# A change to a kernel

A Trainium2 kernel in raw Bass. Each change is traced through the code before it is run; then its result is given, and at the end why.

## The inputs

From the reference program:

~~~python
D_MODEL = 1024
BATCH = 1
SEQ = 256
DEPTH = 1
CTX_LEN = 256
GRID_W = 64
D_MIX = D_MODEL
RW_WIDTH = D_MIX // 2
RW_HEAD = 64
RW_HEADS = RW_WIDTH // RW_HEAD
DECAY_LORA = 64
AAA_LORA = 64
MLA_WIDTH = D_MIX - RW_WIDTH
MLA_HEADS = 8
QK_NOPE = 64
QK_ROPE = 32
QK_DIM = QK_NOPE + QK_ROPE
V_HEAD = MLA_WIDTH // MLA_HEADS
Q_LORA = 384
KV_LORA = 256
AXIS_DIM = QK_ROPE // 2
ROPE_THETA = 10000.0
Q_BLOCK = 128
NORM_EPS = 1e-6
LNX_EPS = 64e-5
ATTN_SCALE = QK_DIM ** -0.5
N_SHIFT = 3 * RW_WIDTH + 2 * DECAY_LORA + 2 * AAA_LORA
MLA_LAT = Q_LORA + KV_LORA + QK_ROPE
D_IN = N_SHIFT + RW_WIDTH + MLA_LAT + MLA_WIDTH
SPLITS = (N_SHIFT, N_SHIFT + RW_WIDTH, N_SHIFT + RW_WIDTH + MLA_LAT)
DEPTH_2 = 2
CHUNK = 64
N_META = 16
N_HEADS = 8
N_KV_HEADS = 2
HEAD_DIM = 128
KV_GROUP = N_HEADS // N_KV_HEADS
ATTN_WIDTH = N_HEADS * HEAD_DIM
IDX_HEADS = 8
IDX_DIM = 64
TOPK_MAX = 256
Q_BLOCK_2 = 64
RNN_WIDTH = D_MODEL
RNN_BLOCKS = 8
RNN_BLOCK_DIM = RNN_WIDTH // RNN_BLOCKS
def setup_inputs(seed=0):
    out = dict(first_inputs(seed))
    for name, value in second_inputs(seed + 1).items():
        if name != "x":
            out[name + "_2"] = value
    return out
def setup_inputs(seed=0):
    import zlib
    import numpy as np
    out = dict(_drawn_inputs(seed))
    spreads = {}
    factors = {'rw_w2': 7.85,
     'rw_a0': 3.393,
     'rw_kk': 3.256,
     'rw_ka': 3.158,
     'rw_lnx_g': 2.97,
     'rw_lnx_b': 4.525,
     'mla_q_norm_g': 8.0,
     'mla_kv_norm_g': 5.397,
     'mix_norm_g_2': 2.793,
     'q_norm_g_2': 8.0,
     'k_norm_g_2': 8.0,
     'rnn_ba_2': 8.0,
     'rnn_bx_2': 8.0,
     'conv_dw_b_2': 4.258,
     'conv_ln_g_2': 6.856,
     'conv_ln_b_2': 6.216,
     'ffn_norm_g_2': 4.344}
    for name, (base, spread) in spreads.items():
        noise = np.random.default_rng([zlib.crc32(name.encode()), seed]).standard_normal(out[name].shape)
        drawn = base * np.exp(spread * noise) if base else spread * noise
        out[name] = jnp.asarray(drawn.astype(out[name].dtype))
    for name, factor in factors.items():
        out[name] = (out[name] * factor).astype(out[name].dtype)
    return out
~~~

## The kernel

This version passes the check below. Parts that the changes do not touch are left out, as marked.

~~~python
from contextlib import ExitStack
import numpy as np
import concourse.bass as bass
from concourse import mybir
F32 = mybir.dt.float32
ALU = mybir.AluOpType
ACT = mybir.ActivationFunctionType
AX_X = mybir.AxisListType.X
P = 128
D = 1024
KD = D // P
TX = 256
T1 = 2 * TX
META = 16
T2 = TX + META
EPS = 1e-6
LNX_EPS = 64e-5
CH = 64
NCH = T1 // CH
MLA_SCALE = 96 ** -0.5
DECAY = float(np.exp(-0.5))
ATT_SCALE = P ** -0.5
IDX_SCALE = 512 ** -0.5
TOPK = 64
BIG = 1e30
TAKEN = -3e38
LAYERS = 2
FT = 22
RING = 4
SLOT = 2048
ARENA = 39168
ADA, WIN, LORA, UQ, UKV, WO1, N1 = 0, 12, 26, 27, 29, 30, 34
(QI_S, KW_S, Q_S, K_S, V_S, XR_S, CV_S, GA_S, YG_S, GT_S, OR_S, OA_S, OC_S, WO_S, FF_S, DN_S, N2) = (
    0, 2, 3, 7, 8, 9, 13, 21, 22, 26, 38, 42, 46, 50, 54, 76, 87)
QI_M, KI_M, WI_M, Q_M, K_M, V_M, XR_M, CV_M, GA_M, YG_M, GT_M, END_M = (
    0, 4, 5, 6, 14, 16, 19, 27, 43, 59, 67, 91)
QT = [(0, META), (META, P), (META + P, P)]
KT = [(0, P), (P, P), (2 * P, T2 - 2 * P)]
# ... lines 39 to 47 left out
def total(spec):
    return sum(n for _, n in spec)
def place(spec, name):
    at = 0
    for known, n in spec:
        if known == name:
            return at, n
        at += n
    raise KeyError(name)
def over(ap, n):
    return ap.unsqueeze(1).broadcast_to((ap.shape[0], n, ap.shape[1]))
def along(ap, n):
    return ap.unsqueeze(2).broadcast_to((ap.shape[0], ap.shape[1], n))
def build(nc, x_h, const0_h, const1_h, const2_h, param1_h, param2_h, meta_h, w1_h, w2_h, out_h):
    with ExitStack() as ctx:
        def sb(name, shape):
            return ctx.enter_context(nc.sbuf_tensor(name, shape, F32))
        def sem(name):
            return ctx.enter_context(nc.semaphore(name))
        PS = ctx.enter_context(nc.psum_tensor("PS", [P, 8, 512], F32))
# ... lines 68 to 71 left out
        H = sb("H", [P, KD, T2])
        smalls = sb("smalls", [P, 640])
        arena = sb("arena", [P, ARENA])
        def shaped(v, *shape):
            if len(shape) == 1:
                return v
            names = "abcde"[:len(shape)]
            return v.rearrange(f"p ({' '.join(names)}) -> p {' '.join(names)}",
                               **{names[i]: shape[i] for i in range(len(shape))})
        def cut(base, *shape):
            n = int(np.prod(shape))
            assert base + n <= ARENA, (base, n)
            return shaped(arena[:, base:base + n], *shape)
        def small(base, *shape):
            n = int(np.prod(shape))
            assert base + n <= 640, (base, n)
            return shaped(smalls[:, base:base + n], *shape)
        def const(buffer, spec, name, *shape):
            at, n = place(spec, name)
            return shaped(buffer[:, at:at + n], *(shape or (n,)))
# ... lines 92 to 103 left out
        XT = cut(0, KD, T1)
        KK = XT[:, :, 0:TX]
        REST = cut(4096, 11, TX)
        KVL = cut(6912, 3, T1)
        HT = cut(8448, KD, T1)
        SQ1 = cut(12544, KD, T1)
        USH = cut(16640, 14, T1)
        SH = cut(8448, 14, T1)
        BON = cut(8448 + 12 * T1, 4, TX)
        KDS = cut(15616, 4, TX)
        BKF = cut(16640, 2, 4, NCH, 2, CH)
        ARF = cut(24832, 2, 4, NCH, 2, CH)
        YF = cut(8448, 2, 4, T1)
        TA, TB, TC = (cut(33024 + i * 2048, 4, T1) for i in range(3))
        QM, KM, VM = cut(24832, 8, TX), cut(26880, 8, T1), cut(30976, 4, 512)
        PM, PTM = cut(33024, 2, 512), cut(34048, 2, 4, TX)
        MT1, MT2, LSQ = cut(36096, 3, 512), cut(37632, 1, 512)[:, 0, :], cut(28928, 3, T1)
        BKS, ARS, BKN = cut(33024, 8, 128), cut(34048, 8, 2, CH), cut(35072, 8, 128)
        UV, MM = cut(36096, 8, 2, CH), cut(37120, 8, 2, 2, CH)
        lent = ring[:, :, :].rearrange("p a b -> p (a b)")
        def lend(i, *shape):
            return shaped(lent[:, 512 * i:512 * i + int(np.prod(shape))], *shape)
        XT8, XL, Z, W, Y = lend(0, 8, P), lend(2, 2, 8, P), lend(6, 8, P), lend(8, 8, P), lend(10, 8, P)
        ST, VS = lend(12, 8, P), lend(14, 8, 2, CH)
        RH = cut(15616, 8, CH)
        SC, MOD, G1 = small(0, KD, 2), small(16, 24, 2), small(64, KD, 2)
        C0, KA1, PC, TOT = small(80, 14), small(96, 4), small(100, 2, 4, NCH), small(164, 4, NCH)
        PCS, MNEG, MSUM, MRS = small(196, 8), small(204, 16), small(220, 16), small(236, 16)
# ... lines 132 to 136 left out
        NT = cut(0, KD, T2)
        AT = cut(0, KD, T2)
# ... lines 139 to 143 left out
        XR = cut(7024, KD, T2 + 3)
        YG = cut(9224, KD, T2)
        CVA = cut(11400, KD, T2 + 30)
        CVG = cut(13816, KD, T2)
        GT = cut(15992, 24, T2)
        FA = cut(15992, FT, T2)
        ISC = cut(22520, 2, T2)
        BI = cut(23064, 2, T2)
        SB = cut(23608, 4, T2)
        PT = cut(24696, 3, 8, T2)
        U4, RG, IG = cut(31224, KD, T2), cut(33400, KD, T2), cut(35576, KD, T2)
        TQ = cut(37752, 4, T2)
        SQ2, RS2 = cut(24696, KD, T2), cut(26872, KD, T2)
        RL = cut(29048, 4, T2)
        MG = RG
        MTB = IG
        SG = cut(22520, 2, T2)
        WI, M8 = small(0, 2, 8), small(16, 8)
        NM, SM, RSM = small(24, 4), small(28, 4), small(32, 4)
        CF, NCF, L1, L2, L3, L4 = (small(40 + 8 * i, 8) for i in range(6))
        EPSB = small(96, 1)
        CSQ = cut(11400, KD, T2)
# ... lines 166 to 188 left out
        STEP_NAMES = (
# ... lines 190 to 198 left out
        def weights(n, *shape):
            return shaped(ring[:, n % RING, 0:int(np.prod(shape))], *shape)
        def slot_wait(pe, n):
            pe.wait_ge(slot_in[n % RING], 16 * (n // RING + 1))
        def halves(h):
            return slice(64 * h, 64 * h + 64)
        def by_chunk(ap):
            return ap.rearrange("p c (n t) -> p (c n) t", t=CH)
        def slots_of(ap, s):
            return ap[:, :, :, s, :].rearrange("p c n t -> p (c n) t")
        def two(ap):
            return ap.rearrange("p c (b t) -> p (c b) t", b=2)
        WIN_TILES = []
# ... lines 212 to 222 left out
        def keep_mla(act, j):
            act.wait_ge(mpt_made, j + 1)
            h, t = divmod(j, 2)
            if h >= 2 and t == 0:
                act.wait_ge(mo_made, h - 1)
            nc.scalar.activation(PTM[:, h % 2, :, P * t:P * t + P],
                                 PS[:, 6 + j % 2, :].rearrange("p (s q) -> p s q", s=4),
                                 ACT.Copy).then_inc(mpt_kept, 1)
        def mla_out(dve, h):
            dve.wait_ge(mo_made, h + 1)
            o = REST[halves(h % 2), 7 + h // 2, :]
            nc.vector.tensor_tensor(o, o, PS[halves(h % 2), h % 2, 0:TX], ALU.mult).then_inc(mo_kept, 1)
        KSQ, RSK = cut(30136, 2, T2), cut(30680, 2, T2)
        consts2_in, block1_over = sem("consts2_in"), sem("block1_over")
        layer_done, layer_go, out_in = sem("layer_done"), sem("layer_go"), sem("out_in")
        LAYER_NAMES = (
# ... lines 239 to 245 left out
        L = dict(zip(LAYER_NAMES, zeroed))
        lw = zeroed[len(L):len(L) + RING]
        assert len(lw) == RING
        ALL_L = list(L.values()) + lw
        def lslot(n, *shape):
            return shaped(ring[:, n % RING, :], *shape)
        def lslot_wait(pe, n):
            pe.wait_ge(lw[n % RING], 16 * (n // RING + 1))
# ... lines 254 to 274 left out
        def tensor_layers(pe):
            mm = nc.tensor.matmul
            NW = slice(0, T2)
            def sum_tiles(src, bank, n, done):
                for k in range(n):
                    last = mm(PS[:, bank, NW], ones, src[:, k, :], start=k == 0, stop=k == n - 1)
                last.then_inc(done, 1)
            def norm_sums(nth):
                for k in range(KD):
                    pe.wait_ge(L["sq"], KD * nth + k + 1)
                    last = mm(PS[:, 4, NW], ones, SQ2[:, k, :], start=k == 0, stop=k == KD - 1)
                last.then_inc(L["sums"], 1)
            def project(n, m):
                lslot_wait(pe, n)
                for f in range(2):
                    if m + f >= 4:
                        pe.wait_ge(L["kept"], m + f - 3)
                    for k in range(KD):
                        if m + f == 0:
                            pe.wait_ge(L["normed"], k + 1)
                        last = mm(PS[:, (m + f) % 4, NW], lslot(n, KD, 256)[:, k, P * f:P * f + P], NT[:, k, :],
                                  start=k == 0, stop=k == KD - 1)
                    last.then_inc(L["made"], 1)
                pe.drain().then_inc(L["slot_used"], 1)
            pe.wait_ge(consts2_in, 32)
            with pe.Fori(0, LAYERS) as l:
                norm_sums(0)
                for i in range(2):
                    project(QI_S + i, QI_M + 2 * i)
                lslot_wait(pe, KW_S)
                w = lslot(KW_S, KD, 256)
                pe.wait_ge(L["kept"], KI_M - 3)
                for h in range(2):
                    for k in range(KD):
                        last = mm(PS[halves(h), KI_M % 4, NW], w[:, k, 0:64], NT[:, k, :], start=k == 0, stop=k == KD - 1)
                last.then_inc(L["made"], 1)
                pe.wait_ge(L["kept"], WI_M - 3)
                for t in range(2):
                    for k in range(KD):
                        last = mm(PS[:, WI_M % 4, 8 * t:8 * t + 8], NT[:, k, META + P * t:META + P * t + P],
                                  w[:, k, 64:72], start=k == 0, stop=k == KD - 1)
                last.then_inc(L["made"], 1)
                pe.drain().then_inc(L["slot_used"], 1)
                for i in range(4):
                    project(Q_S + i, Q_M + 2 * i)
                for j in range(4):
                    last = mm(PS[:, 4 + j, NW], perm64, QIb[:, j, :], start=True, stop=True)
                last.then_inc(L["iswap"], 1)
                project(K_S, K_M)
                lslot_wait(pe, V_S)
                for t, (first, rows) in enumerate(KT):
                    m = V_M + t
                    pe.wait_ge(L["kept"], m - 3)
                    for k in range(KD):
                        last = mm(PS[0:rows, m % 4, 0:256], NT[:, k, first:first + rows],
                                  lslot(V_S, KD, 256)[:, k, :], start=k == 0, stop=k == KD - 1)
                    last.then_inc(L["made"], 1)
                pe.drain().then_inc(L["slot_used"], 1)
                pe.wait_ge(L["iroped"], 1)
                mm(PS[:, 4, NW], perm64, KIb, start=True, stop=True).then_inc(L["iswap2"], 1)
                pe.wait_ge(L["qk_sq"], 1)
                pe.wait_ge(L["iroped"], 2)
                for i in range(4):
                    if i < 3:
                        if i:
                            pe.wait_ge(L["qk_read"], i)
                        for j in range(4 if i < 2 else 2):
                            last = mm(PS[:, 4 + j, NW], ones, SQ2[:, 4 * i + j, :] if i < 2 else KSQ[:, j, :],
                                      start=True, stop=True)
                        last.then_inc(L["qk_sums"], 1)
                    project(XR_S + i, XR_M + 2 * i)
                for i in range(8):
                    if i < 3:
                        if i == 0:
                            pe.wait_ge(L["qk_normed"], 1)
                        else:
                            pe.wait_ge(L["swap_used"], i)
                        for j in range(4 if i < 2 else 2):
                            last = mm(PS[:, 4 + j, NW], perm128, Qb[:, 4 * i + j, :] if i < 2 else Kb[:, j, :],
                                      start=True, stop=True)
                        last.then_inc(L["swapped"], 1)
                    elif i < 7:
                        t, g = divmod(i - 3, 2)
                        if i == 3:
                            pe.wait_ge(L["swap_used"], 3)
                        else:
                            pe.wait_ge(L["relu"], i - 3)
                        for j in range(4):
                            h = 4 * g + j
                            last = mm(PS[:, 4 + j, NW], QIb[halves(h % 2), h // 2, META + P * t:META + P * t + P],
                                      KIb[halves(h % 2), :], start=True, stop=True)
                        last.then_inc(L["logits"], 1)
                    project(CV_S + i, CV_M + 2 * i)
                lslot_wait(pe, GA_S)
                pe.wait_ge(L["u4"], 1)
                for i in range(16):
                    m = GA_M + i
                    pe.wait_ge(L["kept"], m - 3)
                    last = mm(PS[:, m % 4, NW], lslot(GA_S, 16, P)[:, i, :], U4[:, i % 8, :], start=True, stop=True)
                    last.then_inc(L["made"], 1)
                pe.drain().then_inc(L["slot_used"], 1)
                for i in range(4):
                    project(YG_S + i, YG_M + 2 * i)
                pe.wait_ge(L["relu"], 4)
                for r in range(6):
                    t, g = divmod(r, 2)
                    first, rows = QT[t]
                    if r:
                        pe.wait_ge(L["pt_kept"], r)
                    for j in range(4):
                        last = mm(PS[0:rows, 4 + j, NW], Qb[:, 4 * g + j, first:first + rows], Kb[:, g, :],
                                  start=True, stop=True)
                    last.then_inc(L["scores"], 1)
                    for i in range(2):
                        project(GT_S + 2 * r + i, GT_M + 4 * r + 2 * i)
                    pe.wait_ge(L["prob"], r + 1)
                    for j in range(4):
                        for s, (at, n) in enumerate(KT):
                            last = nc.tensor.transpose(PS[0:n, 4 + j, P * s:P * s + rows], SB[0:rows, j, at:at + n],
                                                       ident[0:rows, 0:rows])
                    last.then_inc(L["pt_made"], 1)
                pe.wait_ge(L["pt_kept"], 6)
                for g in range(2):
                    if g:
                        pe.wait_ge(L["o_kept"], 4)
                    for j in range(4):
                        for s, (at, n) in enumerate(KT):
                            last = mm(PS[:, 4 + j, NW], Vb[0:n, s, P * g:P * g + P], PT[0:n, s, 4 * g + j, :],
                                      start=s == 0, stop=s == 2)
                        last.then_inc(L["o_made"], 1)
                pe.wait_ge(L["kept"], END_M)
                pe.wait_ge(L["rnn_over"], 1)
                for i in range(32):
                    b, f = divmod(i, 8)
                    if i == 4:
                        pe.wait_ge(L["o_kept"], 8)
                        pe.wait_ge(L["conv_sum_in"], 1)
                        sum_tiles(CVG, 4, KD, L["conv_sum"])
                    if i == 8:
                        pe.wait_ge(L["conv_sq"], 1)
                        sum_tiles(CSQ, 5, KD, L["conv_sq_sum"])
                    if i == 16:
                        pe.wait_ge(L["conv_out"], 1)
                    if i == 24:
                        pe.wait_ge(L["merged"], 1)
                    src = (YG, AT, CVG, MG)[b]
                    n = OR_S + i // 2
                    if i % 2 == 0:
                        lslot_wait(pe, n)
                    if i >= 4:
                        pe.wait_ge(L["br_kept"], i - 3)
                    for k in range(KD):
                        last = mm(PS[:, i % 4, NW], lslot(n, KD, 256)[:, k, P * (i % 2):P * (i % 2) + P],
                                  src[:, k, :], start=k == 0, stop=k == KD - 1)
                    last.then_inc(L["br_made"], 1)
                    if i % 2:
                        pe.drain().then_inc(L["slot_used"], 1)
                norm_sums(1)
                for i in range(FT):
                    n = FF_S + 2 * (i // 2)
                    f = i % 2
                    if f == 0:
                        lslot_wait(pe, n)
                        lslot_wait(pe, n + 1)
                    if i >= 2:
                        pe.wait_ge(L["gate_kept"], i - 1)
                    for k in range(KD):
                        if i == 0:
                            pe.wait_ge(L["normed"], KD + k + 1)
                        last = mm(PS[:, f, NW], lslot(n, KD, 256)[:, k, P * f:P * f + P], NT[:, k, :],
                                  start=k == 0, stop=k == KD - 1)
                    last.then_inc(L["gate_made"], 1)
                    if i >= 2:
                        pe.wait_ge(L["up_kept"], i - 1)
                    for k in range(KD):
                        last = mm(PS[:, 2 + f, NW], lslot(n + 1, KD, 256)[:, k, P * f:P * f + P], NT[:, k, :],
                                  start=k == 0, stop=k == KD - 1)
                    last.then_inc(L["up_made"], 1)
                    if f:
                        pe.drain().then_inc(L["slot_used"], 2)
                pe.wait_ge(L["gate_kept"], FT)
                pe.wait_ge(L["up_kept"], FT)
                for i in range(FT // 2):
                    lslot_wait(pe, DN_S + i)
                    w = lslot(DN_S + i, 2, D)
                    for k in range(2):
                        for f in range(KD):
                            last = mm(PS[:, f, NW], w[:, k, P * f:P * f + P], FA[:, 2 * i + k, :],
                                      start=i == 0 and k == 0, stop=i == FT // 2 - 1 and k == 1)
                    last.then_inc(L["slot_used"], 1)
                pe.drain().then_inc(L["down_made"], 1)
                pe.sem_inc(layer_done, 1)
                pe.wait_ge(layer_go, l + 1)
        def scalar_layers(act):
            a = nc.scalar.activation
            NW = slice(0, T2)
            def keep(m, out, func, src=None, **more):
                act.wait_ge(L["made"], m + 1)
                a(out, PS[:, m % 4, 0:T2] if src is None else src, func, **more).then_inc(L["kept"], 1)
            def inverse_root(out, sums, n, done):
                a(out, sums, ACT.Ln, bias=EPSB, scale=1.0 / n)
                nc.scalar.drain()
                a(out, out, ACT.Exp, scale=-0.5).then_inc(done, 1)
            act.wait_ge(block1_over, 1)
            act.wait_ge(consts2_in, 32)
            with act.Fori(0, LAYERS) as l:
                for k in range(KD):
                    a(SQ2[:, k, :], H[:, k, :], ACT.Square).then_inc(L["sq"], 1)
                act.wait_ge(L["params"], 16)
                a(L1, q2["lam"], ACT.Abs)
                nc.scalar.drain()
                a(L1, L1, ACT.Exp, scale=-1.0).then_inc(L["lam_exp"], 1)
                act.wait_ge(L["lam_one"], 1)
                a(L2, L3, ACT.Ln).then_inc(L["lam_ln"], 1)
                act.wait_ge(L["sums"], 1)
                inverse_root(RS2[:, 0, :], PS[:, 4, NW], D, L["root"])
                for i in range(4):
                    keep(QI_M + i, QIb[:, i, :], ACT.Copy)
                keep(KI_M, KIb, ACT.Copy)
                keep(WI_M, WI.rearrange("p t h -> p (t h)"), ACT.Copy, src=PS[:, WI_M % 4, 0:16])
                for i in range(8):
                    keep(Q_M + i, Qb[:, i, :], ACT.Copy)
                for i in range(2):
                    keep(K_M + i, Kb[:, i, :], ACT.Copy)
                nc.scalar.drain()
                act.wait_ge(L["normed"], KD)
                a(KSQ, Kb, ACT.Square)
                a(SQ2, Qb, ACT.Square).then_inc(L["qk_sq"], 1)
                for t, (_, rows) in enumerate(KT):
                    keep(V_M + t, Vb[0:rows, t, :], ACT.Copy, src=PS[0:rows, (V_M + t) % 4, 0:256])
                for i in range(8):
                    keep(XR_M + i, XR[:, i, 3:], ACT.Copy)
                    if i % 2 and i < 6:
                        b = i // 2
                        act.wait_ge(L["qk_sums"], b + 1)
                        a(RS2[:, 4 * b:4 * b + 4, :] if b < 2 else RSK, PS[:, 4:8 if b < 2 else 6, NW], ACT.Ln,
                          bias=EPSB, scale=1.0 / P).then_inc(L["qk_read"], 1)
                    if i == 5:
                        nc.scalar.drain()
                        a(RS2, RS2, ACT.Exp, scale=-0.5)
                        a(RSK, RSK, ACT.Exp, scale=-0.5).then_inc(L["qk_root"], 1)
                for i in range(8):
                    if 3 <= i < 7:
                        act.wait_ge(L["logits"], i - 2)
                        if i > 3:
                            act.wait_ge(L["relu_used"], i - 3)
                        a(RL, PS[:, 4:8, 0:T2], ACT.Relu).then_inc(L["relu"], 1)
                    for f in range(2):
                        m = CV_M + 2 * i + f
                        c = 2 * (i // 2) + f
                        if i % 2 == 0:
                            keep(m, CVA[:, c, 30:], ACT.Copy)
                        else:
                            keep(m, CVG[:, c, :], ACT.Sigmoid)
                for i in range(8):
                    keep(GA_M + i, RG[:, i, :], ACT.Sigmoid, bias=q2["ba"][:, i:i + 1])
                for i in range(8):
                    keep(GA_M + 8 + i, IG[:, i, :], ACT.Sigmoid, bias=q2["bx"][:, i:i + 1])
                act.wait_ge(L["qk_sums"], 3)
                act.wait_ge(L["coef"], 1)
                nc.scalar.drain()
                for i in range(8):
                    a(SQ2[:, i, :], RG[:, i, :], ACT.Exp, scale=NCF[:, i:i + 1])
                for i in range(8):
                    last = a(RG[:, i, :], RG[:, i, :], ACT.Tanh, scale=CF[:, i:i + 1])
                last.then_inc(L["decays"], 1)
                for i in range(8):
                    keep(YG_M + i, YG[:, i, :], ACT.Gelu_apprx_tanh)
                    if i == 3:
                        act.wait_ge(L["sq_in"], 1)
                        a(U4, U4, ACT.Sqrt).then_inc(L["b_root"], 1)
                for r in range(6):
                    t, g = divmod(r, 2)
                    first, rows = QT[t]
                    act.wait_ge(L["max"], r + 1)
                    for j in range(4):
                        last = a(SB[0:rows, j, :], SB[0:rows, j, :], ACT.Exp, bias=NM[0:rows, j:j + 1],
                                 accum_out=SM[0:rows, j:j + 1])
                    last.then_inc(L["exp"], 1)
                    for i in range(4):
                        keep(GT_M + 4 * r + i, GT[:, 4 * r + i, :], ACT.Sigmoid)
                    act.wait_ge(L["pt_made"], r + 1)
                    for j in range(4):
                        h = 4 * g + j
                        a(PT[:, 0:2, h, first:first + rows],
                          PS[:, 4 + j, 0:256].rearrange("p (s q) -> p s q", s=2)[:, :, 0:rows], ACT.Copy)
                        n = KT[2][1]
                        last = a(PT[0:n, 2, h, first:first + rows], PS[0:n, 4 + j, 256:256 + rows], ACT.Copy)
                    last.then_inc(L["pt_kept"], 1)
                for h in range(8):
                    act.wait_ge(L["o_made"], h + 1)
                    a(AT[:, h, :], PS[:, 4 + h % 4, 0:T2], ACT.Copy).then_inc(L["o_kept"], 1)
                act.wait_ge(L["conv_cent"], 1)
                a(CSQ, CVG, ACT.Square).then_inc(L["conv_sq"], 1)
                act.wait_ge(L["conv_sq_sum"], 1)
                inverse_root(TQ[:, 0, :], PS[:, 5, NW], D, L["conv_root"])
                act.wait_ge(L["conv_normed"], 1)
                for i in range(8):
                    last = a(CVG[:, i, :], CVG[:, i, :], ACT.Silu, bias=q2["ln_b"][:, i:i + 1],
                             scale=q2["ln_g"][:, i:i + 1])
                last.then_inc(L["conv_out"], 1)
                for k in range(KD):
                    act.wait_ge(L["br_kept"], 25 + k)
                    a(SQ2[:, k, :], H[:, k, :], ACT.Square).then_inc(L["sq"], 1)
                act.wait_ge(L["sums"], 2)
                inverse_root(RS2[:, 0, :], PS[:, 4, NW], D, L["root"])
                for i in range(FT):
                    act.wait_ge(L["gate_made"], i + 1)
                    if i >= 2:
                        act.wait_ge(L["up_kept"], i - 1)
                    a(SG[:, i % 2, :], PS[:, i % 2, 0:T2], ACT.Silu).then_inc(L["gate_kept"], 1)
                act.sem_inc(layer_done, 1)
                act.wait_ge(layer_go, l + 1)
        def vector_layers(dve):
            v = nc.vector
            tt, ts, stt = v.tensor_tensor, v.tensor_scalar, v.scalar_tensor_tensor
            dr = v.drain
            NW = slice(0, T2)
            def norm_model(gain, nth):
                dve.wait_ge(L["root"], nth)
                for k in range(KD):
                    stt(NT[:, k, :], H[:, k, :], gain[:, k:k + 1], RS2[:, 0, :], ALU.mult, ALU.mult
                        ).then_inc(L["normed"], 1)
            def conv_start(c):
                dve.wait_ge(L["kept"], CV_M + 4 * (c // 2) + 2 + c % 2 + 1)
                tt(CVA[:, c, 30:], CVA[:, c, 30:], CVG[:, c, :], ALU.mult)
                dr()
                ts(CVG[:, c, :], CVA[:, c, 0:T2], dw_w[:, c, 0:1], q2["dw_b"][:, c:c + 1], ALU.mult, ALU.add)
                dr()
            def conv_taps(c, lo, hi):
                for j in range(lo, hi):
                    stt(CVG[:, c, :], CVA[:, c, j:j + T2], dw_w[:, c, j:j + 1], CVG[:, c, :], ALU.mult, ALU.add)
                    dr()
            dve.wait_ge(consts2_in, 32)
            with dve.Fori(0, LAYERS) as l:
                v.memset(CVA[:, :, 0:30], 0.0)
                v.memset(XR[:, :, 0:3], 0.0)
                dve.wait_ge(L["lam_exp"], 1)
                ts(L3, L1, 1.0, None, ALU.add)
                v.memset(EPSB, EPS)
                dve.drain().then_inc(L["lam_one"], 1)
                dve.wait_ge(L["lam_ln"], 1)
                ts(L3, L3, -1.0, None, ALU.add)
                dr()
                ts(L4, L3, 0.0, None, ALU.is_equal)
                ts(L3, L3, 1e-30, None, ALU.max)
                dr()
                v.reciprocal(L3, L3)
                tt(L2, L2, L1, ALU.mult)
                tt(L4, L4, L1, ALU.mult)
                dr()
                tt(L2, L2, L3, ALU.mult)
                dr()
                tt(L2, L2, L4, ALU.add)
                ts(L3, q2["lam"], -1.0, 0.0, ALU.mult, ALU.max)
                dr()
                tt(L2, L2, L3, ALU.add)
                dr()
                ts(NCF, L2, -8.0, None, ALU.mult)
                ts(CF, L2, 8.0, None, ALU.mult).then_inc(L["coef"], 1)
                norm_model(q2["mix_g"], 1)
                dve.wait_ge(L["iswap"], 1)
                tt(TQ, PS[:, 4:8, NW], over(sini, 4), ALU.mult)
                tt(QIb, QIb, over(cosi, 4), ALU.mult)
                dr()
                tt(QIb, QIb, TQ, ALU.add).then_inc(L["iroped"], 1)
                dr()
                ts(WI, WI, IDX_SCALE, None, ALU.mult)
                dve.wait_ge(L["iswap2"], 1)
                tt(TQ[:, 0, :], PS[:, 4, NW], sini, ALU.mult)
                tt(KIb, KIb, cosi, ALU.mult)
                dr()
                tt(KIb, KIb, TQ[:, 0, :], ALU.add).then_inc(L["iroped"], 1)
                dve.wait_ge(L["qk_root"], 1)
                stt(Qb, Qb, q2["q_g"], RS2, ALU.mult, ALU.mult)
                stt(Kb, Kb, q2["k_g"], RSK, ALU.mult, ALU.mult).then_inc(L["qk_normed"], 1)
                for c in range(8):
                    dve.wait_ge(L["kept"], XR_M + c + 1)
                    ts(U4[:, c, :], XR[:, c, 0:T2], conv_w[:, c, 0:1], q2["conv_b"][:, c:c + 1], ALU.mult, ALU.add)
                for b in range(3):
                    dve.wait_ge(L["swapped"], b + 1)
                    n = 4 if b < 2 else 2
                    to = Qb[:, 4 * b:4 * b + 4, :] if b < 2 else Kb
                    tt(TQ[:, 0:n, :], PS[:, 4:4 + n, NW], over(sina, n), ALU.mult)
                    tt(to, to, over(cosa, n), ALU.mult)
                    dr()
                    tt(to, to, TQ[:, 0:n, :], ALU.add).then_inc(L["swap_used"], 1)
                    for c in range(8):
                        last = stt(U4[:, c, :], XR[:, c, b + 1:b + 1 + T2], conv_w[:, c, b + 1:b + 2], U4[:, c, :],
                                   ALU.mult, ALU.add)
                    if b < 2:
                        dr()
                last.then_inc(L["u4"], 1)
                v.tensor_copy(ISC, adm[:, 1:3, :])
                dr()
                for i in range(4):
                    t, g = divmod(i, 2)
                    dve.wait_ge(L["relu"], i + 1)
                    for j in range(4):
                        h = 4 * g + j
                        last = stt(ISC[:, t, :], RL[:, j, :], WI[:, t, h:h + 1], ISC[:, t, :], ALU.mult, ALU.add)
                        if j < 3:
                            dr()
                    last.then_inc(L["relu_used"], 1)
                    dr()
                for t in range(2):
                    for _ in range(TOPK // 8):
                        v.max(M8, ISC[:, t, :])
                        dr()
                        v.match_replace(ISC[:, t, :], M8, ISC[:, t, :], TAKEN)
                        dr()
                    ts(BI[:, t, :], ISC[:, t, :], TAKEN / 2, -BIG, ALU.is_gt, ALU.mult)
                dve.wait_ge(L["decays"], 1)
                tt(IG, IG, U4, ALU.mult)
                dr()
                tt(U4, SQ2, SQ2, ALU.mult)
                dr()
                stt(U4, U4, 1.0, RG, ALU.add, ALU.mult).then_inc(L["sq_in"], 1)
                dve.wait_ge(L["b_root"], 1)
                tt(IG, IG, U4, ALU.mult)
                dr()
                for c in range(8):
                    v.tensor_tensor_scan(U4[:, c, :], SQ2[:, c, :], IG[:, c, :], 0.0, ALU.mult, ALU.add)
                for c in range(2):
                    conv_start(c)
                    conv_taps(c, 1, 31)
                dve.wait_ge(L["kept"], YG_M + 8)
                tt(YG, YG, U4, ALU.mult).then_inc(L["rnn_over"], 1)
                for r in range(6):
                    t, g = divmod(r, 2)
                    first, rows = QT[t]
                    bias = adm[0:rows, 0, :] if t == 0 else BI[:, t - 1, :]
                    dve.wait_ge(L["scores"], r + 1)
                    if r:
                        dve.wait_ge(L["pt_made"], r)
                    s = SB[0:rows]
                    stt(s, PS[0:rows, 4:8, NW], ATT_SCALE, over(bias, 4), ALU.mult, ALU.add)
                    dr()
                    v.tensor_reduce(NM[0:rows], s, axis=AX_X, op=ALU.max, negate=True).then_inc(L["max"], 1)
                    conv_start(2 + r)
                    conv_taps(2 + r, 1, 12)
                    dve.wait_ge(L["exp"], r + 1)
                    v.reciprocal(RSM[0:rows], SM[0:rows])
                    dr()
                    tt(s, s, along(RSM[0:rows], T2), ALU.mult).then_inc(L["prob"], 1)
                    conv_taps(2 + r, 12, 31)
                dve.sem_inc(L["conv_sum_in"], 1)
                vector_branches(dve)
                dve.wait_ge(layer_go, l + 1)
        def vector_branches(dve):
            v = nc.vector
            tt, ts, stt = v.tensor_tensor, v.tensor_scalar, v.scalar_tensor_tensor
            dr = v.drain
            NW = slice(0, T2)
            for i in range(32):
                b, f = divmod(i, 8)
                if i == 4:
                    dve.wait_ge(L["conv_sum"], 1)
                    stt(CVG, over(PS[:, 4, NW], 8), -1.0 / D, CVG, ALU.mult, ALU.add).then_inc(L["conv_cent"], 1)
                if i == 9:
                    dve.wait_ge(L["conv_root"], 1)
                    tt(CVG, CVG, over(TQ[:, 0, :], 8), ALU.mult).then_inc(L["conv_normed"], 1)
                dve.wait_ge(L["br_made"], i + 1)
                made = PS[:, i % 4, NW]
                if b == 0:
                    tt(MG[:, f, :], made, GT[:, 8 + f, :], ALU.mult).then_inc(L["br_kept"], 1)
                elif b < 3:
                    gate = GT[:, (0 if b == 1 else 16) + f, :]
                    tt(MTB[:, f, :], made, gate, ALU.mult).then_inc(L["br_kept"], 1)
                    dr()
                    last = tt(MG[:, f, :], MG[:, f, :], MTB[:, f, :], ALU.add)
                    if i == 23:
                        last.then_inc(L["merged"], 1)
                else:
                    tt(H[:, f, :], H[:, f, :], made, ALU.add).then_inc(L["br_kept"], 1)
            dr()
            dve.wait_ge(L["root"], 2)
            for k in range(KD):
                stt(NT[:, k, :], H[:, k, :], q2["ffn_g"][:, k:k + 1], RS2[:, 0, :], ALU.mult, ALU.mult
                    ).then_inc(L["normed"], 1)
            for i in range(FT):
                dve.wait_ge(L["up_made"], i + 1)
                dve.wait_ge(L["gate_kept"], i + 1)
                tt(FA[:, i, :], PS[:, 2 + i % 2, NW], SG[:, i % 2, :], ALU.mult).then_inc(L["up_kept"], 1)
            dve.wait_ge(L["down_made"], 1)
            tt(H[:, :, :], H[:, :, :], PS[:, :, NW], ALU.add)
            dr()
            dve.sem_inc(layer_done, 1)
        def chunk_of(d, emit, s):
            return s + 4 * emit if d == 0 else s * -1 + (4 * emit + 3)
        def quads(d):
            return range(4 * d, 4 * d + 4)
        def q4(bank):
            return bank.rearrange("p (q x) -> p q x", q=4)
        def tensor_steps(pe):
            mm, tr = nc.tensor.matmul, nc.tensor.transpose
            for emit in range(2):
                with pe.Fori(0, 4) as s:
                    for d in range(2):
                        S, b = step_sems[d], 4 * d
                        pe.wait_ge(S["bkv_in"], 1)
                        pe.wait_ge(S["ar_in"], 1)
                        for q in quads(d):
                            c = slice(P * (q % 4), P * (q % 4) + P)
                            for h in range(2):
                                last = mm(PS[:, b + h, c], BKS[halves(h), q, :],
                                          ARS[halves(h), q, :, :].rearrange("p s t -> p (s t)"), start=True, stop=True)
                        last.then_inc(S["m_made"], 1)
                        for q in quads(d):
                            c = slice(P * (q % 4), P * (q % 4) + P)
                            tr(PS[:, b + 2, c], BKS[:, q, :], ident)
                            last = tr(PS[:, b + 3, c], VS[:, q, :, :].rearrange("p s t -> p (s t)"), ident)
                        last.then_inc(S["t_made"], 1)
                    for d in range(2):
                        S, b = step_sems[d], 4 * d
                        pe.wait_ge(S["m_kept"], 1)
                        for q in quads(d):
                            last = tr(PS[:, b, P * (q % 4):P * (q % 4) + P], Y[:, q, :], ident)
                        last.then_inc(S["xt_made"], 1)
                    for l in range(1, 6):
                        for d in range(2):
                            S, b = step_sems[d], 4 * d
                            pe.wait_ge(S["off"], l)
                            pe.wait_ge(S["z_ready"], l)
                            if l == 1:
                                pe.wait_ge(S["xt_kept"], 1)
                            for q in quads(d):
                                last = mm(PS[:, b, P * (q % 4):P * (q % 4) + P], XL[:, l % 2, q, :], Z[:, q, :],
                                          start=True, stop=True)
                            last.then_inc(S["y_made"], 1)
                            if l == 1:
                                pe.wait_ge(S["t_kept"], 1)
                            for q in quads(d):
                                last = tr(PS[:, b + 2, P * (q % 4):P * (q % 4) + P], Z[:, q, :], ident)
                            last.then_inc(S["w_made"], 1)
                        for d in range(2):
                            S, b = step_sems[d], 4 * d
                            pe.wait_ge(S["y_kept"], l)
                            pe.wait_ge(S["w_kept"], l)
                            for q in quads(d):
# ... lines 815 to 1002 left out
        def _(pe):
# ... lines 1004 to 1023 left out
            for n in range(WIN, LORA):
                slot_wait(pe, n)
                for f in range(2):
                    rows, width, dst, _ = WIN_TILES[m - 24]
                    pe.wait_ge(tile_kept, m - 3)
                    lo = T1 - width
                    out = PS[:, m % 4, 0:width] if rows == P else PS[64:96, m % 4, 0:width]
                    for k in range(KD):
                        last = mm(out, weights(n, KD, 256)[:, k, P * f:P * f + rows], HT[:, k, lo:T1],
# ... lines 1033 to 1141 left out
            for n in range(WO1, N1):
                slot_wait(pe, n)
                for f in range(2):
# ... lines 1145 to 1147 left out
                    for k in range(KD):
                        rhs = REST[:, k, :] if k < 4 else REST[:, 7 + k - 4, :]
                        last = mm(PS[:, i % 4, 0:TX], weights(n, KD, 256)[:, k, P * f:P * f + P], rhs,
                                  start=k == 0, stop=k == KD - 1)
# ... lines 1152 to 1158 left out
        def _(act):
            a = nc.scalar.activation
            act.wait_ge(params_in, 16)
            a(SC[:, :, :], c_in.rearrange("p (k c) -> p k c", c=2), ACT.Sigmoid).then_inc(c_sig, 1)
            act.wait_ge(x_in, 16)
            a(SQ1[:, :, :], XT, ACT.Square).then_inc(sq_ready, 1)
# ... lines 1165 to 1169 left out
            for i, (rows, width, dst, func) in enumerate(WIN_TILES):
                m = 24 + i
                act.wait_ge(tile_made, m + 1)
                src = PS[:, m % 4, 0:width] if rows == P else PS[64:96, m % 4, 0:width]
                a(dst, src, func).then_inc(tile_kept, 1)
            nc.scalar.drain()
# ... lines 1176 to 1203 left out
            for d in range(2):
                act.wait_ge(lora_made, d + 1)
                act.wait_ge(dir_ready, d + 1)
                for c in range(4):
                    a(TA[:, c, :], PS[:, 4 + c, :], ACT.Sigmoid, bias=w0[:, d, c:c + 1])
                    last = a(TC[:, c, :], PS[:, c, :], ACT.Sigmoid, bias=a0[:, d, c:c + 1])
                last.then_inc(gates_ready, 1)
                act.wait_ge(logs_ready, d + 1)
# ... lines 1212 to 1225 left out
        def _(pool):
            pool_steps(pool)
        @block.vector
        def _(dve):
# ... lines 1230 to 1326 left out
            for d in range(2):
# ... lines 1328 to 1340 left out
                dve.wait_ge(exps_ready, d + 1)
                end = CH - 1 if d == 0 else 0
                v.tensor_copy(PC[:, d], ARF[:, d, :, :, 1, end])
                dr()
# ... lines 1345 to 1357 left out
                if d == 0:
                    v.tensor_copy(KDS, TC[:, :, TX:T1])
                else:
                    tt(KDS, KDS, TC[:, :, TX:T1], ALU.add)
                for h in range(2):
# ... lines 1363 to 1408 left out
def layout_constants():
    i = np.arange(P)
    r64 = i % 64
    def swap(width):
        m = np.zeros((P, P), np.float32)
        half = width // 2
        for o in range(P):
            first = o % width < half
            m[o + half if first else o - half, o] = -1.0 if first else 1.0
        return m
    t = {"ident": np.eye(P), "ones": np.ones((P, P))}
# ... lines 1420 to 1434 left out
    t["restart"] = np.tile(np.arange(T1) % CH != 0, (P, 1))
# ... lines 1436 to 1447 left out
def columns(a):
    a = np.asarray(a)
    return a.reshape(-1, P).T
def slots(w):
    return w.reshape(KD, P, -1, 256).transpose(2, 1, 0, 3).reshape(-1, P, SLOT)
def padded(a):
    out = np.zeros((P, SLOT), a.dtype)
    out[:, :a.shape[1]] = a
    return out[None]
# ... lines 1457 to 1494 left out
def kernel(**inputs):
# ... lines 1496 to 1510 left out
    args = [nc.dram_tensor(n, a.shape, mybir.dt.from_np(a.dtype), kind="ExternalInput").ap()
            for n, a in arrays.items()]
    args.append(nc.dram_tensor("out_dram", (P, KD, TX), F32, kind="ExternalOutput").ap())
# ... lines 1514 to 1518 left out
~~~

## The check

Each version is built for the chip and then run in the instruction-level simulator with its race detector on. The run must end, and the outputs must be finite and agree with the reference within bounds. A version can fail by a data race, a semaphore race, a deadlock, NaN or inf, wrong values, a read of memory that it has not written, or a refusal by the build. The simulator fills memory that was never written with NaN and refuses most reads of bytes that still belong to an earlier tile.

## Change 1, to the kernel above

~~~diff
--- before.py
+++ after.py
@@ -385,14 +385,14 @@
                         last = mm(PS[0:rows, 4 + j, NW], Qb[:, 4 * g + j, first:first + rows], Kb[:, g, :],
                                   start=True, stop=True)
                     last.then_inc(L["scores"], 1)
-                    for i in range(2):
-                        project(GT_S + 2 * r + i, GT_M + 4 * r + 2 * i)
+                    project(GT_S + 2 * r, GT_M + 4 * r)
                     pe.wait_ge(L["prob"], r + 1)
                     for j in range(4):
                         for s, (at, n) in enumerate(KT):
                             last = nc.tensor.transpose(PS[0:n, 4 + j, P * s:P * s + rows], SB[0:rows, j, at:at + n],
                                                        ident[0:rows, 0:rows])
                     last.then_inc(L["pt_made"], 1)
+                    project(GT_S + 2 * r + 1, GT_M + 4 * r + 2)
                 pe.wait_ge(L["pt_kept"], 6)
                 for g in range(2):
                     if g:
@@ -551,7 +551,7 @@
                         last = a(SB[0:rows, j, :], SB[0:rows, j, :], ACT.Exp, bias=NM[0:rows, j:j + 1],
                                  accum_out=SM[0:rows, j:j + 1])
                     last.then_inc(L["exp"], 1)
-                    for i in range(4):
+                    for i in range(2):
                         keep(GT_M + 4 * r + i, GT[:, 4 * r + i, :], ACT.Sigmoid)
                     act.wait_ge(L["pt_made"], r + 1)
                     for j in range(4):
@@ -561,6 +561,8 @@
                         n = KT[2][1]
                         last = a(PT[0:n, 2, h, first:first + rows], PS[0:n, 4 + j, 256:256 + rows], ACT.Copy)
                     last.then_inc(L["pt_kept"], 1)
+                    for i in range(2, 4):
+                        keep(GT_M + 4 * r + i, GT[:, 4 * r + i, :], ACT.Sigmoid)
                 for h in range(8):
                     act.wait_ge(L["o_made"], h + 1)
                     a(AT[:, h, :], PS[:, 4 + h % 4, 0:T2], ACT.Copy).then_inc(L["o_kept"], 1)
@@ -677,6 +679,10 @@
                             dr()
                     last.then_inc(L["relu_used"], 1)
                     dr()
+                    if i < 3:
+                        if i % 2 == 0:
+                            conv_start(i // 2)
+                        conv_taps(i // 2, 16 if i == 1 else 1, 31 if i == 1 else 16)
                 for t in range(2):
                     for _ in range(TOPK // 8):
                         v.max(M8, ISC[:, t, :])
@@ -684,6 +690,7 @@
                         v.match_replace(ISC[:, t, :], M8, ISC[:, t, :], TAKEN)
                         dr()
                     ts(BI[:, t, :], ISC[:, t, :], TAKEN / 2, -BIG, ALU.is_gt, ALU.mult)
+                conv_taps(1, 16, 31)
                 dve.wait_ge(L["decays"], 1)
                 tt(IG, IG, U4, ALU.mult)
                 dr()
@@ -695,9 +702,7 @@
                 dr()
                 for c in range(8):
                     v.tensor_tensor_scan(U4[:, c, :], SQ2[:, c, :], IG[:, c, :], 0.0, ALU.mult, ALU.add)
-                for c in range(2):
-                    conv_start(c)
-                    conv_taps(c, 1, 31)
+                dr()
                 dve.wait_ge(L["kept"], YG_M + 8)
                 tt(YG, YG, U4, ALU.mult).then_inc(L["rnn_over"], 1)
                 for r in range(6):
@@ -712,12 +717,12 @@
                     dr()
                     v.tensor_reduce(NM[0:rows], s, axis=AX_X, op=ALU.max, negate=True).then_inc(L["max"], 1)
                     conv_start(2 + r)
-                    conv_taps(2 + r, 1, 12)
+                    conv_taps(2 + r, 1, 4)
                     dve.wait_ge(L["exp"], r + 1)
                     v.reciprocal(RSM[0:rows], SM[0:rows])
                     dr()
                     tt(s, s, along(RSM[0:rows], T2), ALU.mult).then_inc(L["prob"], 1)
-                    conv_taps(2 + r, 12, 31)
+                    conv_taps(2 + r, 4, 31)
                 dve.sem_inc(L["conv_sum_in"], 1)
                 vector_branches(dve)
                 dve.wait_ge(layer_go, l + 1)
~~~

### Trace

1. The diff, hunk by hunk.
 - PE attention loop: `project(GT_S + 2 * r, GT_M + 4 * r)` stays ahead of the `prob` wait. `project(GT_S + 2 * r + 1, GT_M + 4 * r + 2)` moves behind `pt_made`. Touches banks 0-3, ring slots, `made`, `kept`, `slot_used`.
 - ACT: keeps 0, 1 stay before the `pt_made` wait, and keeps 2, 3 move behind the `pt_kept` increment. Touches GT, `kept`.
 - DVE index loop: convolution channels 0 and 1 are started and partly run inside the `relu` loop. Touches CVA, CVG, `kept`.
 - DVE after the top-k: `conv_taps(1, 16, 31)`.
 - DVE after the scans: the old loop for channels 0, 1 becomes one `dr()`.
 - DVE attention loop: the tap split moves from 12 to 4.

2. PE and ACT, wait by wait. GT_M is 67. At r=0, PE issues scores, then project m=67, 68, with waits `kept` >= 64 and 65. ACT has done all YG keeps up to m=66, so `kept` reaches 67. After `max` >= 1, ACT runs Exp, then keeps 67 and 68, so `kept` is 69. PE waits `prob` >= 1, transposes and raises `pt_made` to 1, then projects m=69, 70 with waits `kept` >= 66 and 67.
 Could ACT wait for a product that PE has not issued? Before `pt_made`, ACT needs `made` only up to 69, which the first project supplies. Keeps 69 and 70 need `made` 70 and 71, which PE produces without needing `pt_kept`. At r=1, PE waits `pt_kept` >= 1, raised by ACT before those keeps. No cycle appears.

3. A middle trip, r=3: the first project has m=79, 80 with waits 76 and 77; the second has m=81, 82 with waits 78 and 79. ACT had reached 79 at the end of r=2 and reaches 81 before `pt_made` >= 4. The last trip, r=5: second project m=89, 90 waits 86 and 87; ACT keeps 89, 90 bring `kept` to 91, which is END_M, so `pe.wait_ge(L["kept"], END_M)` is met. The range of GT indices is 4r to 4r+3, hence 0 to 23, complete.

4. Ring order: slots are used as GT_S+2r, then GT_S+2r+1, the same sequence as before, each with `lslot_wait` and one `slot_used` increment on a drain. The loading side, in the left-out `sync_layers`, sees the same order of releases, and no new PE wait sits between two of them except `prob`, which does not depend on the second project. `prob` r+1 needs `exp` r+1, and ACT reaches that after the keeps of trip r-1, whose products PE has already issued.

5. PSUM. The projects write banks m%4, that is 0-3; scores and transposes write banks 4-7 through `4 + j`. Can the second project write a bank ACT is still reading? m=69 goes to bank 1, last used by m=65; `kept` >= 66 covers it. m=70 goes to bank 2, last used by 66; `kept` >= 67 covers it. In banks 4-7 the next scores wait `pt_kept` >= r, which sits on the last of ACT's copies. Transposes overwrite scores only after `prob`, which DVE issues after its drained read of `PS[0:rows, 4:8, NW]`. No bank is shared by two engines unordered.

6. NT and AT are both `cut(0, KD, T2)`. The second project at r=5 now reads NT later; does ACT write AT before that read ends? ACT first does `keep(GT_M + 23, ...)`, waiting `made` >= 91, raised by the final matmul of that project, and then waits `o_made`. The Trainium skill's tensor-engine page states that matmuls start and complete in program order, so both waits cover the NT reads.

7. PT spans 24696 to 31224 and covers SQ2, RS2, RL, KSQ and RSK. ACT first writes PT after `pt_made` >= 1, behind `prob` 1, behind the DVE scans that read SQ2 and the RL readers. The moved convolution reads none of that range: CVA is 11400 to 13816 and CVG 13816 to 15992. GT, 15992 to 22520, begins where CVG ends.

8. DVE index loop. At i=0 come `conv_start(0)` and taps 1-15; at i=1 taps 16-30 of channel 0; at i=2 `conv_start(1)` and taps 1-15; after the top-k, taps 16-30 of channel 1. Every tap from 1 to 30 runs once per channel, with tap 0 in `conv_start`, in the same order of addition.
 Does the wait cover the data? `conv_start(0)` waits `kept` >= 27+0+2+0+1 = 30; CVA[0] is m=27 and CVG[0] is m=29, raising `kept` to 30. `conv_start(1)` waits 31; CVA[1] is m=28 and CVG[1] m=30. Both are ordered by the wait. Only ACT increments `kept`, so no other increment can meet it.

9. Can these waits stall the `relu` handshake? ACT issues the first Relu at its i=3, after keeps for i=0..2, so `kept` is already 33. DVE raises `relu_used` on the last stt of each trip before any convolution work, so ACT's `relu_used` >= 1, 2, 3 at i=4, 5, 6 is met without the convolution. PE's first two `relu` waits are likewise unaffected. The handshake holds.

10. The convolution on channels 0 and 1 now overlaps ACT writing CVA channels 4-7 and CVG channels 2-7. Tap j=30 reads CVA columns 30 to 301 of a 302-column row, so it stays inside channel c. CVA[1] ends at 604, where channel 2 starts; CVG[1] ends at 544 of its base, where channel 2 starts. The zero pad `CVA[:, :, 0:30]` was written by DVE at the head of the layer and many drains precede. `dw_w` and `q2["dw_b"]`: their definitions are in the left-out part. In the old order only waits on `relu`, `decays`, `b_root` and `kept` stood between the new place and the old one, and ACT's sole printed input wait is `params` >= 16, which reaches DVE through `lam_exp`, well before the loop. The moved read keeps that chain.

11. DVE hazards at the seams. `last.then_inc(relu_used)` is followed by `dr()`, then the convolution, each op drained; ISC accumulation resumes after that. `ts(BI...)` is followed by taps that drain, and BI is first read at r=1. The removed loop carried drains between the scans and `tt(YG, YG, U4, ...)`; the new `dr()` replaces them. Its removed `kept` waits, 30 and 31, were weaker than the following `kept` >= 67. `sq_in` and `b_root` still pair: ACT at YG i=3 needs only `sq_in`, and DVE raises it after `decays` with no dependence on later keeps.

12. Tap split: `conv_start(2 + r)`, taps 1-3, the `exp` wait, taps 4-30. All run once. `conv_start` drains the negated maximum before anything reuses NM, while SM is read only after `exp` >= r+1. `conv_sum_in` comes after the final drained tap of channel 7, so PE still sums finished CVG.

13. Operands and shapes are those of existing instructions; no buffer is added and no space changes. Semaphore totals per layer are unchanged: `made` and `kept` 91, `pt_made` and `pt_kept` 6, so the left-out reset sees the same end state.

14. Weighing. No step yielded a fault. The riskiest new access is channel 0's product read of CVA and CVG while ACT is still filling later channels, closed by `dve.wait_ge(L["kept"], CV_M + 4 * (c // 2) + 2 + c % 2 + 1)`. The late NT read is next, closed by ACT's `made` >= 91 ahead of AT. The residue is the unseen loading code, whose release order is unchanged. The forecast is that the version should pass.

Verdict before the run: it passes the check (chance of passing: 94 in 100).

### Result

The version passed the check.

## Why change 1 passed

A near version failed with a data race:

~~~text
RaceCondition: Single-core race (core 0)
READ(arena) without proper synchronization with prior op WRITE(arena) which is DVE instruction #800, but this READ is only synchronized with DVE instructions through #799.
Prior Instruction I-6123 : DVE TensorScalarPtr out=[dt.float32@arena_set+31224:[[39168, 128], [1, 272]]] in=[dt.float32@arena_set+24696:[[39168, 128], [1, 272]], 0, dt.float32@arena_set+35576:[[39168, 128], [1, 272]]] op0=AluOpType.mult reverse0=False op1=AluOpType.add reverse1=False apply_transpose=False is_tensor_scalar_addr=False is_scalar_tensor_tensor=True is_tensor_tensor_scan=True negate_second_output=False 
[cut]
~~~

From that version to this one:

~~~diff
--- before.py
+++ after.py
@@ -703,4 +703,5 @@
                 for c in range(8):
                     v.tensor_tensor_scan(U4[:, c, :], SQ2[:, c, :], IG[:, c, :], 0.0, ALU.mult, ALU.add)
+                dr()
                 dve.wait_ge(L["kept"], YG_M + 8)
                 tt(YG, YG, U4, ALU.mult).then_inc(L["rnn_over"], 1)
~~~

The easiest place to break is the seam left by moving the convolution of channels 0 and 1. In the kernel above, `conv_start(c)` and `conv_taps(c, 1, 31)` stood between the scans that write `U4` and `tt(YG, YG, U4, ALU.mult)`; their `dr()` calls also completed the scans before that read. With them moved, only `dve.wait_ge(L["kept"], YG_M + 8)` would stand there, and it counts ACT's keeps, not DVE's own scans. The added `dr()` orders the read after the scans.

The near version lacks that `dr()`, its only difference. Its message names a write at arena 31224, which is `U4` channel 0 (`cut(31224, KD, T2)`), with inputs 24696 (`SQ2`) and 35576 (`IG`) and `is_tensor_tensor_scan=True`: a scan. The reader is cut off; likely it is the `YG` multiply, the next DVE read of `U4`. The rule comes from the message: a DVE read needs synchronisation with an earlier DVE write. The Trainium skill's Vector page agrees that program order alone does not make a same-engine read-after-write safe.

The other moved work is covered: `conv_start` waits `kept` >= 30 and 31, each tap drains, and ACT's `made` >= 91 precedes its writes to `AT` over `NT`.

On a chip. No chip run of this version is shown, and a pass in the simulator leaves that open.

The trace in hindsight. The forecast was right. Step 11 decided it: the removed loop carried drains between the scans and the `YG` multiply, and "the new `dr()` replaces them"; the near run confirms that. Step 14 ranked the channel 0 convolution read and the late `NT` read as riskiest, and left the scan seam out of its weighing. Step 4 relied on left-out `sync_layers` for the loading side, step 10 on left-out definitions of `dw_w` and `q2`, and step 13 on the left-out reset; the pass settles these doubts for the simulator only. These three remarks in the trace are wrong, none of which changes the forecast. Step 11 says that `BI` is first read at r=1, but `t, g = divmod(r, 2)` keeps `t` at 0 for r=0 and r=1, so `BI[:, t - 1, :]` is first read at r=2, still after the drains. Step 9 says that `relu_used` >= 1, 2, 3 is met without the convolution; that holds only for the first, since the second and third increments stand behind the convolution work of earlier trips in DVE's order, and what prevents a stall is that `kept` is already 33 when the first Relu is issued. Step 10 calls `params` ACT's sole printed input wait, but `act.wait_ge(consts2_in, 32)` is printed too, and DVE has the same wait.

To carry over. When a block of drained DVE work is moved away from between a DVE write and a DVE read of the same buffer, check that a drain remains there; a wait on another engine's counter that does not follow the write does not order it.
